# A change to a kernel

A Trainium2 kernel in raw Bass. Each change is traced through the code before it is run; then its result is given, and at the end why.

## The inputs

From the reference program:

~~~python
D_MODEL = 1024
BATCH = 1
SEQ = 1024
DEPTH = 1
N_HEADS = 8
HEAD_DIM = 64
V_HEAD_DIM = 2 * HEAD_DIM
ATTN_QK_WIDTH = 2 * N_HEADS * HEAD_DIM
ATTN_V_WIDTH = N_HEADS * V_HEAD_DIM
Q_BLOCK = 128
POOL_WINDOWS = (2, 4, 8, 16)
POOL_GROUPS = len(POOL_WINDOWS)
POOL_GROUP_DIM = 128
POOL_WIDTH = POOL_GROUPS * POOL_GROUP_DIM
N_BRANCHES = 2
IN_WIDTH = 2 * ATTN_QK_WIDTH + ATTN_V_WIDTH + POOL_WIDTH + N_BRANCHES * D_MODEL
PEER_HEADS = 8
PEER_KEYS = 128
PEER_EXPERTS = PEER_KEYS * PEER_KEYS
PEER_QUERY_DIM = 256
PEER_HALF = PEER_QUERY_DIM // 2
PEER_TOPK = 16
PEER_CHUNK = 128
DN_ALPHA = (2.0 * DEPTH) ** 0.25
DN_BETA = (8.0 * DEPTH) ** -0.25
LN_EPS = 1e-5
kernel_name = "hybrid_diffattn_pool_peer_deepnorm"
_drawn_inputs = setup_inputs
def setup_inputs(seed: int = 0) -> dict:
    key = jax.random.key(seed)
    ks = jax.random.split(key, 22)
    n = lambda k, shape, s: jax.random.normal(k, shape, jnp.float32) * s
    L, D = DEPTH, D_MODEL
    return {
        "x": n(ks[0], (BATCH, SEQ, D), 1.0),
        "w_in": n(ks[1], (L, D, IN_WIDTH), D ** -0.5),
        "b_gate": n(ks[2], (L, N_BRANCHES * D), 0.01),
        "lambda_q1": n(ks[3], (L, HEAD_DIM), 0.1),
        "lambda_k1": n(ks[4], (L, HEAD_DIM), 0.1),
        "lambda_q2": n(ks[5], (L, HEAD_DIM), 0.1),
        "lambda_k2": n(ks[6], (L, HEAD_DIM), 0.1),
        "subln_g": 1.0 + n(ks[7], (L, V_HEAD_DIM), 0.02),
        "w_attn_proj": n(ks[8], (L, ATTN_V_WIDTH, D), ATTN_V_WIDTH ** -0.5 * DN_BETA),
        "pool_w": n(ks[9], (L, POOL_GROUPS, POOL_GROUP_DIM, POOL_GROUP_DIM), POOL_GROUP_DIM ** -0.5),
        "pool_scale": 1.0 + n(ks[10], (L, POOL_WIDTH), 0.02),
        "w_pool_proj": n(ks[11], (L, POOL_WIDTH, D), POOL_WIDTH ** -0.5 * DN_BETA),
        "w_out": n(ks[12], (L, D, D), D ** -0.5 * DN_BETA),
        "ln1_g": 1.0 + n(ks[13], (L, D), 0.02),
        "ln1_b": n(ks[14], (L, D), 0.01),
        "peer_wq": n(ks[15], (L, D, PEER_HEADS * PEER_QUERY_DIM), D ** -0.5),
        "peer_subkeys": n(ks[16], (L, PEER_HEADS, 2, PEER_KEYS, PEER_HALF), PEER_HALF ** -0.5),
        "peer_u": n(ks[17], (L, PEER_EXPERTS, D), D ** -0.5),
        "peer_v": n(ks[18], (L, PEER_EXPERTS, D), DN_BETA),
        "ln2_g": 1.0 + n(ks[19], (L, D), 0.02),
        "ln2_b": n(ks[20], (L, D), 0.01),
    }
def setup_inputs(seed=0):
    import zlib
    import numpy as np
    out = dict(_drawn_inputs(seed))
    spreads = {}
    factors = {'b_gate': 7.396,
     'lambda_q1': 3.446,
     'lambda_k1': 2.922,
     'lambda_q2': 33.45,
     'subln_g': 4.057,
     'pool_scale': 3.931,
     'ln2_g': 8.029,
     'ln2_b': 16.718}
    for name, (base, spread) in spreads.items():
        noise = np.random.default_rng([zlib.crc32(name.encode()), seed]).standard_normal(out[name].shape)
        drawn = base * np.exp(spread * noise) if base else spread * noise
        out[name] = __import__('jax').numpy.asarray(drawn.astype(out[name].dtype))
    for name, factor in factors.items():
        out[name] = (out[name] * factor).astype(out[name].dtype)
    return out
~~~

## The kernel

This version passes the check below. Parts that the changes do not touch are left out, as marked.

~~~python
import itertools
from contextlib import ExitStack
import numpy as np
import concourse.bass as bass
from concourse import mybir
F32 = mybir.dt.float32
I32 = mybir.dt.int32
U32 = mybir.dt.uint32
ACT = mybir.ActivationFunctionType
ALU = mybir.AluOpType
AX = mybir.AxisListType
P = 128
T = 1024
D = 1024
TT = T // P
DC = D // P
HALF = 512
H = 8
DH = 64
DV = 128
PG = 4
WINDOWS = (2, 4, 8, 16)
RH = 8
NK = 128
TOPK = 16
ALPHA = 2.0 ** 0.25
EPS = 1e-5
LAM_INIT = 0.2
SCALE = DH ** -0.5
MASK = -1.0e30
KB = 1024
BASE = 16512
HP = 2 * RH
CAND = TOPK * TOPK
SLOTS = RH * TOPK
RING = 8
GROUP = 2
DIAGS = 4
NEG = -3.0e38
PE_AHEAD = 2
SEARCH_AHEAD = 24
STEPS_AT = [2 if j < 5 else 1 if j < 13 else 0 for j in range(TOPK)]
LATE_STEPS = [3 if 8 <= j < 14 else 0 for j in range(TOPK)]
PAD = 16
CA, CP = H, PG
NP, NGATE = PG, 2 * DC
SBUFS = 4
RAWS = 3
LAST_SLOT = SLOTS * TT
GTS = (2, 3, 3)
NG = len(GTS)
T0S = tuple(sum(GTS[:g]) for g in range(NG))
KTS = tuple(T0S[g] + GTS[g] for g in range(NG))
WS = tuple(P * n for n in GTS)
OLD = tuple(P * n for n in T0S)
NSTEPS = tuple(H * n for n in GTS)
STEP0 = tuple(sum(NSTEPS[:g]) for g in range(NG + 1))
SAVED = KTS[NG - 2]
DIRECT = T0S[:-1]
LOADED = [n for n in range(SAVED) if n not in DIRECT]
GATES_AT = (1,) * (H - 1) + (9,)
SEQ = [("p", i) for i in range(NP)] + [(r, 0) for r in "qkv"]
for _h in range(H):
    SEQ += [(r, _h + 1) for r in "qkv"] if _h + 1 < H else []
    SEQ += [("g", sum(GATES_AT[:_h]) + j) for j in range(GATES_AT[_h])]
UNITS = len(SEQ)
UNIT_OF = {use: i for i, use in enumerate(SEQ)}
FIRST_OF = {"q": 0, "k": H, "v": 2 * H, "p": 3 * H, "g": 3 * H + NP}
STEP = (6, 5, 7)
BRANCH_LEN = (9, 4, 6)
NORM_LEN = (12, 7, 9)
SCORE_TIMES = ((-16, -9, -2, 7, 20, 33, 46, 59, 72), tuple(range(216, 216 + 12 * RH + 1, 12)),
               tuple(range(598, 598 + 16 * RH + 1, 16)))
DRAIN = (19, 23, 26)
T_N = tuple(SCORE_TIMES[g][0] - 15 - NORM_LEN[g] * GTS[g] for g in range(NG))
T_B = tuple(T_N[g] - 3 - BRANCH_LEN[g] * DC for g in range(NG))
T_A = tuple(T_B[g] - DRAIN[g] - STEP[g] * (NSTEPS[g] - 1) for g in range(NG))
FIRST_UNITS = (tuple(T_A[0] - 30 + 4 * i for i in range(7)),
               (-23, -21, -8, -3, -1, 1, 3),
               tuple(T_A[2] - 32 + 4 * i for i in range(7)))
LAST_UNITS = ((0, 2, 5, 7, 10, 12, 15, 17, 20),) + (tuple(range(0, 27, 3)),) * 2
HEAD_UNITS = ((0, 3, 6, 9), (0, 3, 6, 11), (0, 4, 8, 16))
EARLY = T_A[0] + 30
PARKED = (T0S[1] + 1, T0S[1] + 2)
DO_LOGIT = (1, 1, 1)
DO_EXP = (3, 5, 6)
DO_MIX = (5, 7, 8)
DO_TURN = (8, 8, 10)
TURN_LEN = (2, 2, 3)
DO_ACROSS = (9, 9, 11)
DO_VALUES = (11, 12, 16)
DO_OSB = (12, 13, 17)
DO_SQUARE = (13, 14, 18)
DO_ROOT = (15, 16, 20)
DO_OT = (22, 24, 27)
SCORE_GAP = (2, 2, 3)
OSB = (2, 3, 2)
def unit_times(g):
    times = list(FIRST_UNITS[g])
    for h in range(H):
        begin = T_A[g] + STEP[g] * GTS[g] * h
        times += [begin + t for t in (LAST_UNITS[g] if h == H - 1 else HEAD_UNITS[g])]
    return times
UNIT_T = [unit_times(g) for g in range(NG)]
def unit_at(g, i):
    return UNIT_T[g][i]
def evacuated_at(g, i):
    if g == NG - 1 and i < UNITS - GATES_AT[-1]:
        return unit_at(g, i) + 3
    return unit_at(g, i) + (2 if g else 3) + (4 if (g, i) == (1, 1) else 0)
def pooled_at(g, i):
    return unit_at(g, i) + (13 if (g, i) == (1, 1) else 7)
def step_at(g, k):
    return T_A[g] + STEP[g] * k
def branch_at(g, n):
    return T_B[g] + BRANCH_LEN[g] * n
def norm_at(g, n):
    return T_N[g] + NORM_LEN[g] * n
def score_at(g, h):
    return SCORE_TIMES[g][h]
def query_at(g, i):
    begin, end = SCORE_TIMES[g][i // 2:i // 2 + 2]
    return begin + (end - begin) // 2 * (i % 2)
def query_len(g, i):
    begin, end = SCORE_TIMES[g][i // 2:i // 2 + 2]
    return (end - begin) // 2
def tile_of(g, k):
    return T0S[g] + k % GTS[g]
def chunks(g, k):
    keys = (tile_of(g, k) + 1) * P
    return [min(HALF, keys - begin) for begin in range(0, keys, HALF)]
TURNS = [0] + list(itertools.accumulate(len(chunks(g, k)) for g in range(NG) for k in range(NSTEPS[g])))
def turn_no(g, k, c):
    return TURNS[STEP0[g] + k] + c
def score_no(g, k, c, wh):
    return 2 * turn_no(g, k, c) + wh
def pool_steps(g, i):
    return (1 if g in (0, NG - 1) else 2) + (i + 1) + (2 if g == 0 else 0)
POOL_STEPS = [0] + list(itertools.accumulate(pool_steps(g, i) for g in range(NG) for i in range(NP)))
def merged(*streams):
    heads = [[next(stream, None), stream] for stream in streams]
    while True:
        live = [head for head in heads if head[0] is not None]
        if not live:
            return
        head = min(live, key=lambda item: item[0])
        yield head[0]
        head[0] = next(head[1], None)
def woven(stream):
    due = [next(stream, None)]
    def advance(slot):
        while due[0] is not None and due[0] <= slot:
            due[0] = next(stream, None)
    return advance
def all_stages(stage):
    return merged(*(stage(g) for g in range(NG)))
def final_pad(i):
    return 2 - i % 2
def by_vector(t):
    if not 3 <= t % SLOTS < SLOTS - 4:
        return False
    return t % 2 == 1 and t < score_at(NG - 1, RH)
PE_SUMS = list(itertools.accumulate(0 if by_vector(t) else 1 for t in range(LAST_SLOT)))
DVE_SUMS = list(itertools.accumulate(1 if by_vector(t) else 0 for t in range(LAST_SLOT)))
BASED = [n for n in range(TT) if any(by_vector(t) for t in range(SLOTS * n, SLOTS * (n + 1)))]
class Place:
    def __init__(self, nc):
        self.nc = nc
    def __call__(self, name, kib, shape, dtype=F32):
        return self.nc.alloc_sbuf_tensor_at(name, shape, dtype, offset=int(BASE + kib * KB))
def turned_at(g, i):
    return unit_at(g, i) + (4, 3, 5)[g]
def score_chunk_at(g, k, c):
    return step_at(g, k) + SCORE_GAP[g] * c
def lent(slot):
    return slot >= 78 and 14 <= slot % SLOTS < 118
def values_lent(g, k):
    return g > 0 and lent(step_at(g, k) + DO_VALUES[g])
def output_lent(g, k):
    return g > 0 and lent(step_at(g, k) + DO_OT[g])
def scores_behind(g, k):
    at = step_at(g, k) + DO_OT[g]
    return sum(2 for j in range(NSTEPS[g]) for c in range(len(chunks(g, j))) if score_chunk_at(g, j, c) <= at) + score_no(
        g, 0, 0, 0)
def output_behind(g, k):
    at = [j for j in range(NSTEPS[g]) if not output_lent(g, j) and step_at(g, j) + DO_OT[g] < step_at(g, k)]
    return STEP0[g] + at[-1] + 1 if g and at else 0
def last_lent(n, is_lent, offset):
    uses = [STEP0[g] + k for g in range(1, NG) for k in range(NSTEPS[g])
            if is_lent(g, k) and (step_at(g, k) + offset[g]) // SLOTS == n]
    return uses[-1] + 1 if uses else 0
def exponent_at(g):
    begin = TOPK * g - SEARCH_AHEAD + 14
    steps = [step_at(j, k) + DO_EXP[j] for j in range(1, NG) for k in range(NSTEPS[j])]
    return min([slot for slot in steps if begin <= slot < begin + 6], default=begin)
def build(nc, ctx, a, ident, k_scr, v_scr, b_scr, y_scr, s_scr, out):
    at = Place(nc)
    x_raw = [at(f"x{g}", (105, 0, 0)[g], [P, DC, WS[g]]) for g in range(NG)]
    w_raw = [[at(f"w{g}{r}", (113, 12, 12)[g] + 4 * r, [P, DC, P]) for r in range(RAWS)] for g in range(NG)]
    q = [[at(f"q{g}{u}", (125, 24, 42)[g] + u * WS[g] / 256, [P, WS[g]]) for u in range(2)] for g in range(NG)]
    keys = [[at(f"k{g}{u}", (127, 27, 57.5)[g] + u * KTS[g] / 2, [P, KTS[g] * P]) for u in range(2)] for g in range(NG)]
    vals = [[at(f"v{g}{u}", (129, 32, 65.5)[g] + u * KTS[g] / 2, [P, KTS[g], DV]) for u in range(2)] for g in range(NG)]
    vT = [at(f"vT{g}", (131, 37, 45)[g], [P, WS[g]]) for g in range(NG)]
    bias = [at(f"bias{g}", (165, 38.5, 46.5)[g], [P, T]) for g in range(NG)]
    e = [[at(f"e0{u}", 132 + 2 * u, [P, 2, KTS[0] * P]) for u in range(2)], [at("e1", 42.5, [P, 2, KTS[1] * P])] * 2,
         [at("e2", 30, [P, 2, KTS[2] * P])] * 2]
    p_a = [[at(f"a0{u}", 181 + u, [P, KTS[0] * P]) for u in range(2)], [at("a1", 47.5, [P, KTS[1] * P])] * 2,
           [at("a2", 38, [P, KTS[2] * P])] * 2]
    aT = [[at(f"aT0{u}", 183 + u, [P, KTS[0] * P]) for u in range(2)],
          [at(f"aT1{c}", 50 + 2 * c, [P, (HALF, P)[c]]) for c in range(2)],
          [at(f"aT2{c}", 50.5 + 2 * c, [P, HALF]) for c in range(2)]]
    junk = [at(f"junk{g}", (185, 64.5, 103.5)[g], [P, DV]) for g in range(NG)]
    osb_0, osb_1, osb_2 = at("osb0", 206.25, [P, DV]), at("osb1", 206.75, [P, DV]), at("osb2", 65, [P, DV])
    pad = [[at(f"pad{g}{i}", (132, 42.5, 30)[g] + i * (PAD + WS[g]) / 256, [P, PAD + WS[g]]) for i in range(3)]
           for g in range(NG)]
    pw_raw = [at(f"pw{g}", (181, 47.5, 38)[g], [P, PG, P]) for g in range(NG)]
    pm = [at(f"pm{g}", (153, 52.5, 24)[g], [P, PG, WS[g]]) for g in range(NG)]
    o_all = [at(f"o{g}", (157, 68, 73.5)[g], [P, H, WS[g]]) for g in range(NG)]
    gates_0 = at("gates0", 137, [P, NGATE, WS[0]])
    gates_1 = [at("gates1a", 58.5, [P, 4, WS[1]]), at("gates1b", 80, [P, 10, WS[1]]), at("gates1c", 20, [P, 2, WS[1]])]
    gates_2 = [at("gates2a", 54.5, [P, 2, WS[2]]), at("gates2b", 85.5, [P, 12, WS[2]]), at("gates2c", 20, [P, 2, WS[2]])]
    wc = [[at(f"wc0{n}", 24 + 6 * n, [P, CA + CP, P]) for n in range(DC)]]
    wc += [[at(f"wc{g}{r}", ((95, 36), (0, 6))[g - 1][r], [P, CA + CP, P]) for r in range(2)] for g in range(1, NG)]
    wo = [[at(f"wo{g}{c}", (range(105, 137, 4), (0, 4, 8, 12, 16, 24, 28, 32), (12, 16, 30, 34, 38, 57.5, 61.5, 65.5))[g][c],
              [P, D]) for c in range(DC)] for g in range(NG)]
    xs = [at(f"xs{g}", (153, 36, 69.5)[g], [P, D]) for g in range(NG)]
    ytok = [at(f"ytok{u}", 181 + 4 * u, [P, D]) for u in range(2)]
    zn = [ytok, [ytok[0]] + [at(f"zn1{u}", 40 + 4 * u, [P, D]) for u in range(2)],
          [ytok[1]] + [at(f"zn2{u}", 77 + 4 * u, [P, D]) for u in range(2)]]
    gb1 = [at(f"gb1{g}", (189, 68, 0)[g], [P, 2, D]) for g in range(NG)]
    yT = [[at(f"yT{g}{half}", ((74, 78), (52.5, 95), (46.5, 24))[g][half], [P, DC // 2, WS[g]]) for half in range(2)]
          for g in range(NG)]
    wq = [[at(f"wq{g}{r}", ((82, 86), (48, 76), (8, 42))[g][r], [P, D]) for r in range(2)] for g in range(NG)]
    wq_early = [at(f"wq_early{r}", 65 + 4 * r, [P, D]) for r in range(2)]
    kT = [at(f"kT{g}", (90, 80, 85.5)[g], [P, HP, NK]) for g in range(NG)]
    qT = [[at(f"qT{g}{r}", (98, 101, 93.5)[g] + r * WS[g] / 256, [P, WS[g]]) for r in range(2)] for g in range(NG)]
    s_out = [[at(f"s_out{g}{r}", (100, 88)[g] + r * (GTS[g] - 1), [P, GTS[g] - 1, 2 * NK]) for r in range(2)]
             for g in range(NG - 1)]
    s_all = at("s_all", 53, [P, RH, GTS[2], 2 * NK])
    iota = at("iota", 58, [P, T], I32)
    lam_in = at("lam_in", 62, [P, 4, DH])
    lam_t = at("lam_t", 63, [P, 2, DH])
    st_a = at("st_a", 104, [P, 64])
    mx, nmx, den, ssq, rstd_a = st_a[:, 0:4], st_a[:, 4:6], st_a[:, 6:8], st_a[:, 21:23], st_a[:, 23:25]
    rden = [st_a[:, 32 + 2 * i:34 + 2 * i] for i in range(4)]
    ms, mhalf_a, neglam, o_gain, le, lexp, ratio = (st_a[:, 25:27], st_a[:, 13:14], st_a[:, 14:15], st_a[:, 15:16],
                                                 st_a[:, 16:18], st_a[:, 18:20], st_a[:, 20:21])
    tail = at("tail", 104.25, [P, PG, PAD])
    bg = at("bg", 104.5, [P, 2 * DC])
    psc = at("psc", 104.5625, [P, PG])
    count = at("count", 104.625, [P, PAD])
    icount = at("icount", 104.6875, [P, PAD], I32)
    st1 = at("st_c", 104.75, [P, 20])
    stats1, mv1, rstd1, nmr1, var1, mhalf1 = (st1[:, 0:12], st1[:, 12:14], st1[:, 14:15], st1[:, 15:16], st1[:, 16:17],
                                              st1[:, 17:18])
    ring = [at(f"ring{r}", 105 + 8 * r, [P, 2 * D]) for r in range(RING)]
    s = [at(f"s{i}", 169 + i, [P, 2, NK]) for i in range(SBUFS)]
    s2 = at("s2", 173, [P, 2, NK])
    cand = at("cand", 174, [P, CAND])
    cand2 = at("cand2", 175, [P, CAND])
    hot = at("hot", 175, [P, TOPK, TOPK])
    diag = [at(f"diag{i}", 176 + 0.5 * i, [P, P]) for i in range(DIAGS)]
    best = at("best", 178, [P, RH, TOPK])
    gate = at("gate", 178.5, [P, RH, TOPK])
    idx = at("idx", 179, [P, SLOTS], U32)
    dot = at("dot", 179.5, [P, SLOTS])
    gel = at("gel", 180, [P, SLOTS])
    coef = at("coef", 180.5, [P, SLOTS])
    z = [at(f"z_e{i}", 189 + 4 * i, [P, D]) for i in range(2)]
    gb = at("gb_e", 197, [P, 2, D])
    top = at("top", 205, [P, 2, TOPK])
    topi = at("topi", 205.125, [P, 2, TOPK], U32)
    topf = at("topf", 205.25, [P, 2, TOPK])
    ab = at("ab", 205.375, [P, 2, TOPK], U32)
    abf = at("abf", 205.5, [P, 2, TOPK])
    rc = at("rc", 205.625, [P, 2, TOPK])
    besti = at("besti", 205.75, [P, TOPK], U32)
    i16 = at("i16", 205.8125, [P, TOPK])
    i16_raw = at("i16_raw", 205.875, [P, TOPK], I32)
    esum = at("esum", 206, [P, RH])
    st = at("st_e", 206.125, [P, 20])
    stats, mv, rstd, nmr, var, mhalf = (st[:, 0:12], st[:, 12:14], st[:, 14:15], st[:, 15:16], st[:, 16:17],
                                        st[:, 17:18])
    ps = [ctx.enter_context(nc.psum_tensor(f"w_ps{i}", [P, HALF], F32)) for i in range(4)]
    o_ps = [[ctx.enter_context(nc.psum_tensor(f"r_o{u}{half}", [P, HALF], F32)) for half in range(2)] for u in range(2)]
    def gate_at(g, j):
        if g == 0:
            return gates_0[:, j]
        part = (gates_1, gates_2)[g - 1]
        first = (4, 2)[g - 1]
        if j < first:
            return part[0][:, j]
        return part[1][:, j - first] if j < NGATE - 2 else part[2][:, j - NGATE + 2]
    def unit_bank(g, i):
        return ps[i % 2] if g == 0 else ps[0]
    def pool_bank(g, i):
        return ps[2 + i % 2] if g == 0 else ps[3]
    def score_bank(g, wh):
        return o_ps[0][wh] if g == 0 else ps[1 + wh]
    def turn_bank(g, k):
        return ps[2 + k % 2] if g == 0 else ps[3]
    def value_bank(g, k):
        if values_lent(g, k):
            return o_ps[((step_at(g, k) + DO_VALUES[g]) // SLOTS + 1) % 2][0]
        return o_ps[1][0] if g == 0 else ps[3]
    def out_bank(g, k):
        if output_lent(g, k):
            return o_ps[((step_at(g, k) + DO_OT[g]) // SLOTS + 1) % 2][1]
        return o_ps[1][1] if g == 0 else ps[2]
    def branch_bank(g, n, which):
        return o_ps[n % 2][which] if g == 0 else ps[2 * (n % 2) + which]
    def mix_bank(g, half):
        return o_ps[0][half] if g == 0 else ps[half]
    def flip_bank(g, half):
        return o_ps[1][half] if g == 0 else ps[2 + half]
    def query_bank(g):
        return o_ps[1][0] if g == 0 else ps[1]
    def compare_bank(g):
        return o_ps[1][1] if g == 0 else ps[2]
    def sem(name):
        return ctx.enter_context(nc.semaphore("r_" + name))
# ... lines 322 to 361 left out
    def osb_of(g, k):
        return (osb_0, osb_1, osb_2)[k % OSB[g]]
    def y_of(n):
        if n < T0S[2]:
            return ytok[n % 2]
        return zn[2][n - T0S[2]]
    def branch_weights(g, n):
        return wc[0][n] if g == 0 else wc[g][n % 2]
    def query_weights(g, hp):
        return wq_early[hp - 2] if g == 0 and hp in (2, 3) else wq[g][hp % 2]
    def query_count(g, hp):
        return 16 * (hp // 2 + (0 if hp >= 4 else 1)) if g == 0 else 16 * (HP // 2 * g + hp // 2)
    @block.sync
    def _(sp):
        def units(g):
            for i in range(UNITS):
                if i < RAWS:
                    yield (T_A[0] - 60 + (2 if i else 0), EARLY + 1, norm_at(1, GTS[1]) + 9)[g]
                    if g == NG - 1 and i == 0:
                        sp.wait_ge(mixed, 2 * KTS[g - 1])
                else:
                    yield unit_at(g, i - RAWS) + 3
                    sp.wait_ge(unit, UNITS * g + i - RAWS + 1)
                kind, j = SEQ[i]
                sp.dma_start(w_raw[g][i % RAWS][:], a["w_in"][FIRST_OF[kind] + j]).then_inc(w_in[g][i % RAWS], 16)
# ... lines 387 to 414 left out
        def keys_out(g):
            old = slice(OLD[g], OLD[g] + WS[g])
            for h in range(H):
                count = H * g + h
                yield unit_at(g, UNIT_OF["v", h]) + 6
                sp.wait_ge(evac, UNITS * g + UNIT_OF["k", h] + 1)
                sp.dma_start(k_scr[h, :, old], keys[g][h % 2][:, old]).then_inc(k_saved[h % 2], 16)
                sp.wait_ge(v_copied, count + 1)
                sp.dma_start(v_scr[h, :, T0S[g]:KTS[g]], vals[g][h % 2][:, T0S[g]:KTS[g]]).then_inc(v_saved[h % 2], 16)
        def keys_back(g):
            for h in range(H):
                yield step_at(g, GTS[g] * h - 3) if h > 1 else (0, branch_at(0, DC) + 3, score_at(1, RH) + 1)[g]
                if h == 0 and g == 1:
                    sp.wait_ge(merge_done, DC)
                elif h == 0:
                    sp.wait_ge(q_unit, HP * g)
                if h >= 2:
                    k = GTS[g] * (h - 1) - 1
                    sp.wait_ge(s_ready, score_no(g, k, len(chunks(g, k)) - 1, 1) + 1)
                sp.wait_ge(k_saved[h % 2], 16 * (H // 2 * (g - 1) + h // 2 + 1))
                sp.dma_start(keys[g][h % 2][:, 0:OLD[g]], k_scr[h, :, 0:OLD[g]]).then_inc(k_back[h % 2], 16)
        def values_back(g):
            for h in range(H):
                yield step_at(g, GTS[g] * (h - 1)) + 8 if h > 1 else (0, branch_at(0, DC) + 3, score_at(1, RH) + 1)[g]
                if h == 0 and g == 1:
                    sp.wait_ge(merge_done, DC)
                elif h == 0:
                    sp.wait_ge(q_unit, HP * g)
                if h >= 2:
                    sp.wait_ge(o_done, STEP0[g] + GTS[g] * (h - 1))
                sp.wait_ge(v_saved[h % 2], 16 * (H // 2 * (g - 1) + h // 2 + 1))
                sp.dma_start(vals[g][h % 2][:, 0:T0S[g]], v_scr[h, :, 0:T0S[g]]).then_inc(v_back[h % 2], 16)
        def load_branch(g, n):
            if n >= 2:
                sp.wait_ge(c_unit, 2 * (DC * g + n) - 2)
            sp.dma_start(wc[g][n % 2][:], a["w_branch"][n]).then_inc(c_in[n % 2], 16)
        def load_query(g, hp):
            if g == 0 and hp in (2, 3):
                return
            if hp >= 2:
                sp.wait_ge(q_unit, HP * g + hp - (3 if g == 0 and hp in (4, 5) else 1))
            sp.dma_start(wq[g][hp % 2][:], a["wq"][hp]).then_inc(wq_in[hp % 2], 16)
        def load_keys(g):
            sp.dma_start(kT[g][:], a["keysT"]).then_inc(k_in, 16)
        def rest(g):
# ... lines 460 to 471 left out
            else:
# ... lines 473 to 475 left out
                load_branch(g, 1)
            yield step_at(g, NSTEPS[g] - 1) + DO_VALUES[g] + 1
            sp.wait_ge(unit, UNITS * (g + 1))
            sp.wait_ge(o_done, STEP0[g + 1])
# ... lines 480 to 504 left out
        def first_norm_out():
            for i, t in enumerate(PARKED):
                n = t - T0S[1]
                yield norm_at(1, n + 1) + 11
                sp.wait_ge(y1_ready, t + 1)
                sp.dma_start(y_scr[i], zn[1][n][:]).then_inc(y1_out, 16)
        def scoring(g):
            for i in range(HP):
                yield query_at(g, i) + query_len(g, i)
                if i + 2 < HP:
                    load_query(g, i + 2)
        def scores_out(g):
            rows = slice(T0S[g] + 1, KTS[g])
            for h in range(RH):
                yield score_at(g, h + 1) + 3
                sp.wait_ge(s_copied, HP * g + 2 * h + 2)
                sp.dma_start(s_scr[h, :, rows], s_out[g][h % 2][:]).then_inc(s_stored[h % 2], 16)
        def stage(g):
            parts = [units(g), tokens(g), rest(g), scoring(g)]
            if g < NG - 1:
                parts += [keys_out(g), scores_out(g)]
            if g:
                parts += [keys_back(g), values_back(g)]
            if g == 1:
                parts.append(first_norm_out())
            return merged(*parts)
        def search_in(k):
            n, h = k // RH, k % RH
            if n not in LOADED:
                return
            sp.wait_ge(s_used, k - SBUFS + 1)
            sp.wait_ge(s_stored[h % 2], 16 * (RH // 2 * (0 if n < KTS[0] else 1) + h // 2 + 1))
            sp.dma_start(s[k % SBUFS][:], s_scr[h, :, n]).then_inc(s_in[k % SBUFS], 16)
        def tokens_in(n):
            i = PARKED.index(n)
            sp.wait_ge(joined, 2 * n - 2)
            sp.wait_ge(y1_out, 16 * (i + 1))
            sp.dma_start(ytok[n % 2][:], y_scr[i]).then_inc(y_in[i], 16)
        def store(n):
            sp.wait_ge(ready, n + 1)
            sp.dma_start(out[n], z[n % 2][:]).then_inc(stored[n % 2], 16)
# ... lines 546 to 560 left out
    def _(pool):
# ... lines 562 to 579 left out
        def roots(g):
            for k in range(NSTEPS[g]):
                m = STEP0[g] + k
                yield step_at(g, k) + DO_ROOT[g]
                pool.wait_ge(ssq_ready, m + 1)
                own = slice(m % 2, m % 2 + 1)
                nc.gpsimd.tensor_scalar(ms[:, own], ssq[:, own], 1.0 / DV, EPS, ALU.mult, ALU.add).then_inc(root_step, 1)
                pool.wait_ge(root_step, m + 1)
                nc.gpsimd.tensor_tensor(rstd_a[:, own], ms[:, own], mhalf_a, ALU.pow).then_inc(rstd_a_ready, 1)
                pool.wait_ge(rstd_a_ready, m + 1)
                nc.gpsimd.tensor_scalar(osb_of(g, k)[:], osb_of(g, k)[:], rstd_a[:, own], None, ALU.mult).then_inc(on_ready, 1)
        def first_norms(g):
            for n in range(GTS[g]):
                t = T0S[g] + n
                yield norm_at(g, n + 1) + 6
                pool.wait_ge(stat1, 4 * t + 4)
                if t:
                    pool.wait_ge(zn_ready, t)
                nc.gpsimd.tensor_tensor(rstd1, var1, mhalf1, ALU.pow).then_inc(rstd1_ready, 1)
        def stage(g):
            return merged(roots(g), first_norms(g))
        def root(n):
            pool.wait_ge(stat_step, 4 * n + 4)
            nc.gpsimd.tensor_tensor(rstd, var, mhalf, ALU.pow).then_inc(rstd_ready, 1)
# ... lines 604 to 624 left out
    def _(act):
# ... lines 626 to 653 left out
        def values_in(g, i):
            h = SEQ[i][1]
            act.wait_ge(v_turned, H * g + h + 1)
            if h >= 2:
                act.wait_ge(o_done, STEP0[g] + GTS[g] * (h - 1))
                if g < NG - 1:
                    act.wait_ge(v_saved[h % 2], 16 * (H // 2 * g + h // 2))
            nc.scalar.activation(vals[g][h % 2][:, T0S[g]:KTS[g]],
                                 unit_bank(g, i)[:, 0:WS[g]].rearrange("p (t d) -> p t d", t=GTS[g]),
                                 ACT.Copy).then_inc(v_copied, 1)
        def units(g):
            for i in range(UNITS):
                yield evacuated_at(g, i)
                if g == 0 and SEQ[i] == ("g", 0):
                    act.wait_ge(bg_halved, 1)
                act.wait_ge(unit, UNITS * g + i + 1)
                evacuate(g, i)
                if SEQ[i][0] == "v":
                    yield turned_at(g, i) + (2 if g == NG - 1 else 1)
                    values_in(g, i)
        def pooling(g):
            for i in range(NP):
                yield pooled_at(g, i) + 1
                act.wait_ge(pm_unit, NP * g + i + 1)
                nc.scalar.activation(pm[g][:, i], pool_bank(g, i)[:, 0:WS[g]], ACT.Copy,
                                     scale=psc[:, i:i + 1]).then_inc(pm_scaled, 1)
        def exponents(g):
            for k in range(NSTEPS[g]):
                m = STEP0[g] + k
                n = (tile_of(g, k) + 1) * P
                yield step_at(g, k) + DO_EXP[g]
                act.wait_ge(mx_ready, m + 1)
                for wh in range(2):
                    nc.scalar.activation(e[g][k % 2][:, wh, 0:n], e[g][k % 2][:, wh, 0:n], ACT.Exp,
                                         bias=nmx[:, wh:wh + 1], accum_out=den[:, wh:wh + 1]).then_inc(e_ready, 1)
        def turned_out(g):
            for k in range(NSTEPS[g]):
                m = STEP0[g] + k
                for c, n in enumerate(chunks(g, k)):
                    yield step_at(g, k) + DO_ACROSS[g] + TURN_LEN[g] * c
                    act.wait_ge(a_turned, turn_no(g, k, c) + 1)
                    if g == 0 and k >= 2:
                        act.wait_ge(o_done, m - 1)
                    elif g:
                        act.wait_ge(o_done, m)
                    nc.scalar.activation(aT[g][c if g else k % 2][:, 0:n], turn_bank(g, k)[:, 0:n],
                                         ACT.Copy).then_inc(aT_copied, 1)
        def transposed(g):
            for k in range(NSTEPS[g]):
                m = STEP0[g] + k
                h, j = k // GTS[g], k % GTS[g]
                yield step_at(g, k) + DO_OT[g] + 1
                act.wait_ge(on_turned, m + 1)
                if g == 1 and k == 0:
                    act.wait_ge(q_unit, 4)
                if g == 1 and k == GTS[g] * 4:
                    act.wait_ge(q_unit, HP * g)
                nc.scalar.activation(o_all[g][:, h, j * P:(j + 1) * P], out_bank(g, k)[:, 0:P], ACT.Copy,
                                     scale=o_gain).then_inc(o_ready, 1)
        def head_norm(g):
            for k in range(NSTEPS[g]):
                m = STEP0[g] + k
                yield step_at(g, k) + DO_SQUARE[g]
                act.wait_ge(o_copied, m + 1)
                if m >= 2:
                    act.wait_ge(root_step, m - 1)
                nc.scalar.activation(junk[g][:], osb_of(g, k)[:], ACT.Square,
                                     accum_out=ssq[:, m % 2:m % 2 + 1]).then_inc(ssq_ready, 1)
        def first_norms(g):
            for n in range(GTS[g]):
                t = T0S[g] + n
                yield norm_at(g, n + 1) + 9
                act.wait_ge(nmr1_ready, t + 1)
                nc.scalar.activation(zn[g][n][:], zn[g][n][:], ACT.Identity, scale=rstd1,
                                     bias=nmr1).then_inc(zn_ready, 1)
        def flipped(g):
            for n in range(GTS[g]):
                t = T0S[g] + n
                yield norm_at(g, n + 1) + 14
                for half in range(2):
                    act.wait_ge(tr_ready, 2 * t + half + 1)
                    nc.scalar.activation(yT[g][half][:, :, n * P:(n + 1) * P],
                                         flip_bank(g, half)[:].rearrange("p (c t) -> p c t", c=DC // 2),
                                         ACT.Copy).then_inc(tr_copied, 1)
        def queries(g):
            for i in range(HP):
                hp = HP * g + i
                yield query_at(g, i) + query_len(g, i)
                act.wait_ge(q_unit, hp + 1)
                if i >= 2:
                    act.wait_ge(scored, hp - 1)
                nc.scalar.activation(qT[g][i % 2][:], query_bank(g)[:, 0:WS[g]], ACT.Copy).then_inc(q_copied, 1)
# ... lines 746 to 766 left out
        def stage(g):
            return merged(units(g), pooling(g), turned_out(g), transposed(g), exponents(g), head_norm(g), first_norms(g),
                          flipped(g), queries(g), scores_out(g))
        def exponent(g):
            h = g % RH
            act.wait_ge(exp_in, g + 1)
            nc.scalar.activation(gate[:, h, :], gate[:, h, :], ACT.Exp,
                                 accum_out=esum[:, h:h + 1]).then_inc(exp_out, 1)
        def shares():
            for g in range(1, RH * TT):
                yield exponent_at(g)
                exponent(g)
        def normalize(n):
            act.wait_ge(nmr_ready, n + 1)
            nc.scalar.activation(z[n % 2][:], z[n % 2][:], ACT.Identity, scale=rstd, bias=nmr).then_inc(yn_ready, 1)
        def coefficients(n, slot):
            t = SLOTS * n + slot
            h = slot // TOPK
            act.wait_ge(dotted, t + GROUP)
            if slot % TOPK == 0:
                act.wait_ge(gate_ready, t // TOPK + 1)
            nc.scalar.activation(gel[:, slot:slot + GROUP], dot[:, slot:slot + GROUP], ACT.Gelu).then_inc(gelu_out, 1)
            act.wait_ge(gelu_out, t // GROUP + 1)
            for j in range(GROUP):
                e_ = slot % TOPK + j
                nc.scalar.activation(coef[:, slot + j:slot + j + 1], gel[:, slot + j:slot + j + 1], ACT.Copy,
                                     scale=gate[:, h, e_:e_ + 1]).then_inc(coef_ready, 1)
            for j in range(GROUP):
                if by_vector(t + j):
                    continue
# ... lines 797 to 815 left out
        for n in range(TT):
            for slot in range(0, SLOTS, GROUP):
                coefficients(n, slot)
                if n and slot == 20:
                    normalize(n - 1)
                advance(SLOTS * n + slot + GROUP)
        normalize(TT - 1)
    @block.vector
    def _(dve):
        spread_i = i16[:].unsqueeze(1).to_broadcast([P, TOPK, TOPK])
        PER = 17
        def setup():
            dve.wait_ge(lam_loaded, 16 * 5)
            for i in range(2):
                nc.vector.tensor_tensor_reduce(lam_t[:, i, :], lam_in[:, 2 * i, :], lam_in[:, 2 * i + 1, :], 1.0, 0.0,
                                               ALU.mult, ALU.add, le[:, i:i + 1]).then_inc(lam_step, 1)
            nc.vector.tensor_scalar(o_gain, o_gain, 1.0 - LAM_INIT, None, ALU.mult).then_inc(lam_step, 1)
# ... lines 833 to 855 left out
                def then(ins):
                    ins.then_inc(p_step, 1)
                    steps[0] += 1
                    return steps[0]
# ... lines 860 to 938 left out
        def outputs(g):
            for k in range(NSTEPS[g]):
                m = STEP0[g] + k
                yield step_at(g, k) + DO_OSB[g]
                dve.wait_ge(o_done, m + 1)
                if k >= OSB[g]:
                    dve.wait_ge(on_turned, m - OSB[g] + 1)
                elif m:
                    dve.wait_ge(on_turned, STEP0[g])
                nc.vector.tensor_scalar(osb_of(g, k)[:], value_bank(g, k)[:, 0:DV], rden[m % 4][:, 0:1], None,
                                        ALU.mult).then_inc(o_copied, 1)
# ... lines 950 to 1007 left out
        def stage(g):
            return merged(pooling(g), logits(g), outputs(g), branches(g), residuals(g), first_norms(g))
        def scores_of(k):
            n, h = k // RH, k % RH
            if n in DIRECT:
                dve.wait_ge(s_direct, HP * DIRECT.index(n) + 2 * h + 2)
            elif n in LOADED:
                use = sum(1 for j in range(k) if j // RH in LOADED and j % SBUFS == k % SBUFS)
                dve.wait_ge(s_in[k % SBUFS], 16 * (use + 1))
            else:
                dve.wait_ge(s_copied, HP * (NG - 1) + 2 * h + 2)
                return s_all[:, h, n - SAVED].rearrange("p (a b) -> p a b", a=2)
            return s[k % SBUFS]
# ... lines 1021 to 1023 left out
            def seal(ins):
                ins.then_inc(step, 1)
                return next(steps)
# ... lines 1027 to 1096 left out
        def invert(g):
            h = g % RH
            dve.wait_ge(exp_out, g + 1)
            nc.vector.reciprocal(esum[:, h:h + 1], esum[:, h:h + 1]).then_inc(inverted, 1)
        def share(g):
            h = g % RH
            dve.wait_ge(inverted, g + 1)
            nc.vector.tensor_scalar(gate[:, h, :], gate[:, h, :], esum[:, h:h + 1], None,
                                    ALU.mult).then_inc(gate_ready, 1)
        def join(n, half):
            if half == 0:
                dve.wait_ge(summed, PE_SUMS[SLOTS * (n + 1) - 1])
                if n >= 2 and n not in BASED:
                    dve.wait_ge(stored[n % 2], 16 * (n // 2))
            cols = slice(half * HALF, (half + 1) * HALF)
            if n in BASED:
                dve.wait_ge(vsummed, DVE_SUMS[SLOTS * (n + 1) - 1])
                nc.vector.tensor_tensor(z[n % 2][:, cols], z[n % 2][:, cols], o_ps[n % 2][half][:], ALU.add).then_inc(joined, 1)
                return
            nc.vector.scalar_tensor_tensor(z[n % 2][:, cols], y_of(n)[:, cols], ALPHA, o_ps[n % 2][half][:],
                                           ALU.mult, ALU.add).then_inc(joined, 1)
        def lay_base(n):
            if n >= 2:
                dve.wait_ge(stored[n % 2], 16 * (n // 2))
            nc.vector.tensor_scalar(z[n % 2][:], y_of(n)[:], ALPHA, None, ALU.mult).then_inc(z_based, 1)
        def add_row(t):
            n, slot = t // SLOTS, t % SLOTS
            dve.wait_ge(coef_ready, t + 1)
            dve.wait_ge(z_based, BASED.index(n) + 1)
            if DVE_SUMS[t] > 1:
                dve.wait_ge(vsummed, DVE_SUMS[t] - 1)
            nc.vector.scalar_tensor_tensor(z[n % 2][:], ring[t % RING][:, D:], coef[:, slot:slot + 1], z[n % 2][:],
                                           ALU.mult, ALU.add).then_inc(vsummed, 1)
        def spreads(n, half):
            dve.wait_ge(joined, 2 * n + half + 1)
            nc.vector.bn_stats(stats[:, 6 * half:6 * half + 6],
                               z[n % 2][:, half * HALF:(half + 1) * HALF]).then_inc(stat_step, 1)
        def moments(n):
            dve.wait_ge(stat_step, 4 * n + 2)
            nc.vector.bn_aggr(mv, stats).then_inc(stat_step, 1)
        def variance(n):
            dve.wait_ge(stat_step, 4 * n + 3)
            nc.vector.tensor_scalar(var, mv[:, 1:2], EPS, None, ALU.add).then_inc(stat_step, 1)
        def shift(n):
            dve.wait_ge(rstd_ready, n + 1)
            nc.vector.tensor_scalar(nmr, mv[:, 0:1], rstd, -1.0, ALU.mult, ALU.mult).then_inc(nmr_ready, 1)
        def gain(n):
            dve.wait_ge(yn_ready, n + 1)
            nc.vector.tensor_tensor(z[n % 2][:], z[n % 2][:], gb[:, 0], ALU.mult).then_inc(scaled, 1)
        def offset(n):
            dve.wait_ge(scaled, n + 1)
            nc.vector.tensor_tensor(z[n % 2][:], z[n % 2][:], gb[:, 1], ALU.add).then_inc(ready, 1)
# ... lines 1149 to 1163 left out
        def product(n, slot):
            t = SLOTS * n + slot
            r = t % RING
            dve.wait_ge(row_in[r], 16 * (t // RING + 1))
            nc.vector.tensor_tensor_reduce(ring[r][:, 0:D], ring[r][:, 0:D], y_of(n)[:], 1.0, 0.0, ALU.mult,
                                           ALU.add, dot[:, slot:slot + 1]).then_inc(dotted, 1)
# ... lines 1170 to 1208 left out
    def _(pe):
# ... lines 1210 to 1298 left out
        def bank_free(slot):
            if slot < SLOTS:
                pe.wait_ge(s_copied, HP)
            else:
                pe.wait_ge(joined, 2 * (slot // SLOTS))
        def values(g):
            for k in range(NSTEPS[g]):
                m = STEP0[g] + k
                h = k // GTS[g]
                yield step_at(g, k) + DO_VALUES[g]
                pe.wait_ge(aT_copied, turn_no(g, k + 1, 0) if k + 1 < NSTEPS[g] else TURNS[STEP0[g + 1]])
                pe.wait_ge(v_copied, H * g + h + 1)
# ... lines 1311 to 1314 left out
                if values_lent(g, k):
                    bank_free(step_at(g, k) + DO_VALUES[g])
                blocks = tile_of(g, k) + 1
                for b in range(blocks):
# ... lines 1319 to 1323 left out
        def outs(g):
            for k in range(NSTEPS[g]):
                m = STEP0[g] + k
                yield step_at(g, k) + DO_OT[g]
                pe.wait_ge(on_ready, m + 1)
                if k:
                    pe.wait_ge(o_ready, m)
                if output_lent(g, k):
                    bank_free(step_at(g, k) + DO_OT[g])
                elif g:
                    pe.wait_ge(logit_done, scores_behind(g, k))
                nc.tensor.transpose(out_bank(g, k)[:, 0:P], osb_of(g, k)[:], ident[:]).then_inc(on_turned, 1)
# ... lines 1336 to 1410 left out
        def compares(g):
            for i in range(HP):
                hp = HP * g + i
                yield query_at(g, i) + query_len(g, i) + 1
                pe.wait_ge(q_copied, hp + 1)
                if i:
                    pe.wait_ge(s_copied, hp)
                for j in range(GTS[g]):
                    ins = nc.tensor.matmul(compare_bank(g)[:, j * NK:(j + 1) * NK], qT[g][i % 2][:, j * P:(j + 1) * P],
                                           kT[g][:, i, :], start=True, stop=True)
                ins.then_inc(scored, 1)
        def stage(g):
            return merged(units(g), pooling(g), scores(g), turns(g), values(g), outs(g), branches(g), mixes(g), flips(g),
                          queries(g), compares(g))
        def spread(n, slot):
# ... lines 1426 to 1432 left out
            if slot == 0 and n:
                if last_lent(n - 1, values_lent, DO_VALUES):
                    pe.wait_ge(o_copied, last_lent(n - 1, values_lent, DO_VALUES))
                if last_lent(n - 1, output_lent, DO_OT):
                    pe.wait_ge(o_ready, last_lent(n - 1, output_lent, DO_OT))
            for half in range(2):
                ins = nc.tensor.matmul(o_ps[n % 2][half][:], diag[(u - 1) % DIAGS][:],
# ... lines 1440 to 1449 left out
def program(nc, a, out):
    at = Place(nc)
    k_scr = nc.dram_tensor("k_scr", (H, P, SAVED * P), F32).ap()
    v_scr = nc.dram_tensor("v_scr", (H, P, SAVED, DV), F32).ap()
    b_scr = nc.dram_tensor("b_scr", (P, T), F32).ap()
    y_scr = nc.dram_tensor("y_scr", (len(PARKED), P, D), F32).ap()
    s_scr = nc.dram_tensor("s_scr", (RH, P, SAVED, 2 * NK), F32).ap()
    ident = at("ident", 207.25, [P, P])
    with ExitStack() as ctx:
        build(nc, ctx, a, ident, k_scr, v_scr, b_scr, y_scr, s_scr,
              out[0].rearrange("(n p) d -> n p d", p=P))
def kernel(**inputs):
# ... lines 1462 to 1482 left out
    aps = {k: nc.dram_tensor(k, v.shape, F32, kind="ExternalInput").ap() for k, v in arrays.items()}
    out = nc.dram_tensor("out", (1, T, D), F32, kind="ExternalOutput").ap()
# ... lines 1485 to 1487 left out
~~~

## The check

Each version is built for the chip and then run in the instruction-level simulator with its race detector on. The run must end, and the outputs must be finite and agree with the reference within bounds. A version can fail by a data race, a semaphore race, a deadlock, NaN or inf, wrong values, a read of memory that it has not written, or a refusal by the build. The simulator fills memory that was never written with NaN and refuses most reads of bytes that still belong to an earlier tile.

## Change 1, to the kernel above

~~~diff
--- before.py
+++ after.py
@@ -71,7 +71,7 @@
 NORM_LEN = (12, 7, 9)
 SCORE_TIMES = ((-16, -9, -2, 7, 20, 33, 46, 59, 72), tuple(range(216, 216 + 12 * RH + 1, 12)),
                tuple(range(598, 598 + 16 * RH + 1, 16)))
-DRAIN = (19, 23, 26)
+DRAIN = (19, 23, 28)
 T_N = tuple(SCORE_TIMES[g][0] - 15 - NORM_LEN[g] * GTS[g] for g in range(NG))
 T_B = tuple(T_N[g] - 3 - BRANCH_LEN[g] * DC for g in range(NG))
 T_A = tuple(T_B[g] - DRAIN[g] - STEP[g] * (NSTEPS[g] - 1) for g in range(NG))
@@ -87,12 +87,12 @@
 DO_MIX = (5, 7, 8)
 DO_TURN = (8, 8, 10)
 TURN_LEN = (2, 2, 3)
-DO_ACROSS = (9, 9, 11)
-DO_VALUES = (11, 12, 16)
-DO_OSB = (12, 13, 17)
-DO_SQUARE = (13, 14, 18)
-DO_ROOT = (15, 16, 20)
-DO_OT = (22, 24, 27)
+DO_ACROSS = (9, 9, 12)
+DO_VALUES = (11, 12, 17)
+DO_OSB = (12, 13, 19)
+DO_SQUARE = (13, 14, 20)
+DO_ROOT = (15, 16, 22)
+DO_OT = (22, 24, 29)
 SCORE_GAP = (2, 2, 3)
 OSB = (2, 3, 2)
 def unit_times(g):
~~~

### Trace

1. The diff in order.
 - `DRAIN` for g=2 goes 26 to 28. It feeds `T_A[2]`, and so every step time and unit time of the last group.
 - `DO_ACROSS` 11 to 12 and `DO_VALUES` 16 to 17 (g=2): PE value matmuls and ACT copies into `aT`, bank `ps[3]` or a lent `o_ps`.
 - `DO_OSB` 17 to 19, `DO_SQUARE` 18 to 20, `DO_ROOT` 20 to 22: DVE, ACT and Pool, `osb`, `ssq`.
 - `DO_OT` 27 to 29: PE transposes, bank `ps[2]` or lent `o_ps`; also the helpers `output_lent`, `scores_behind`, `output_behind`.
 No buffer, shape or semaphore is added.

2. Absolute times. `GTS = (2, 3, 3)`, `NSTEPS[2]` = 24. `T_N[2]` = 598-15-27 = 556; `T_B[2]` = 556-3-48 = 505; `T_A[2]` = 505-28-161 = 316, formerly 318. So step k sits at 316+7k.
 - Scores and logits come 2 slots earlier, and turns too: 326+7k instead of 328+7k.
 - Across: 328+7k instead of 329+7k. Values: 333+7k instead of 334+7k.
 - OSB 335+7k, square 336+7k, root 338+7k, outs 345+7k: all unchanged.
 The last out is at 345+161 = 506 and its ACT copy at 507, as before, against `T_B[2]` = 505, also as before. The handover to the branches keeps its place.

3. OSB, square and root. Their absolute times are fixed and their mutual order is fixed. Ring of two `osb_of(g, k)`: `outputs` at k waits `on_turned >= m - 1`, that is, the transpose of k-2, at 345+7(k-2) = 331+7k, before 335+7k. Square waits `o_copied`, root waits `ssq_ready`. This closes.

4. Which values are lent. `lent` needs slot % 128 in 14..117. Values k at 333+7k: k=0 gives 77, k=5 gives 368, remainder 112, lent; k=6 gives 375, remainder 119; k=7 gives 382, remainder 126; k=8 gives 389, remainder 5; k=9 gives 396, remainder 12: not lent; k=10 gives 403, remainder 19, lent; k=23 gives 494, remainder 110, lent. The old times gave 376, 383, 390, 397, the same set. So for k=6..9, `value_bank` returns `ps[3]`, which is also `turn_bank` of every step of g=2.

5. Order of turns and values on PE. Relative to step k, values k is at 17. Turn chunk 0 of step k+1 is at 7+10 = 17, taking the turn times from `DO_TURN` and `TURN_LEN`, as the ACT side does with `DO_ACROSS`; the yield line in `turns` is left out. Formerly values was at 16, one slot ahead. Now they tie. `merged` takes `min(live, key=lambda item: item[0])`, which keeps the first of equals, and the PE `stage` list reads `scores(g), turns(g), values(g), outs(g)`. So turn (k+1, chunk 0) is now put in the PE queue ahead of values k. In g=1, values is at 12 and the next turn at 5+8 = 13: still the old order.

6. Can turn (7, chunk 0) go ahead of values 6? Both use `ps[3]`. The waits of `turns` are partly left out, so the surrounding printed waits have to settle it. In the old order turn 7 overwrote `ps[3]` after values 6, whose result DVE reads in `outputs`. DVE runs the mix of step 7 at offset 8 (DO_MIX), and `outputs` of step 6 at 17-7 = 10, hence later; so readiness of the mixed probabilities does not imply `o_copied` for step 6. The out of step 6 is later still. The passing kernel therefore needed PE to wait for `o_copied` through step 6 (count 40+7 = 47) before that turn. With that wait, PE stands on `o_copied >= 47`, which needs `outputs` 6, which does `dve.wait_ge(o_done, m + 1)`, signalled by values 6, now behind the stopped turn in the same queue. That is a cycle.

7. Does the cycle vanish if the hidden wait has another form? Suppose turn 7 chunk 0 does run first. Its result must leave `ps[3]` through ACT: `elif g:` `act.wait_ge(o_done, m)` with m=47, which needs values 0..6 of the group done. So ACT cannot copy turn 7 before values 6. But values 6 must write `ps[3]`, columns 0..127, on top of the uncopied turn. If values waits for the bank, it waits for `aT_copied` of turn 7 and the cycle returns. The printed wait, `turn_no(g, k + 1, 0)`, covers only the chunks of step 6; with nothing more, values 6 would destroy the transposed probabilities. No arrangement of the unseen lines makes steps 6 to 9 right in this order.

8. Lent steps, k=0..5. Values go to `o_ps`, so turn (k+1) ahead of values k need not conflict on the bank. If the hidden wait is unconditional, the stop comes already at turn 1, at slot 333; if it is conditional on lending, at slot 375. The kind is the same.

9. Scores and outs on `ps[2]`. Outs j at 29+7j; `output_behind` for step k keeps j with 29+7j < 7k, that is j <= k-5, formerly j <= k-4 (27 < 28). Not lent: 345+7j gives j=5 (380, remainder 124), 6, 7, and 23. Scores of step 9: chunk 0 at 379, chunk 1 at 382, after outs 5 at 380. `output_behind(2, 9)` now excludes j=5, so, if `scores` relies on that helper, chunk 1 may write `ps[2]` while ACT copies out 5. The use of the helper is in lines left out. The Trainium skill's PSUM page says that a TensorE write and a ScalarE read of one bank and quadrant at once raise a collision, so this would be a real race. It lies at slot 382, after the stop at 375.

10. Scores chunk 1 of step k+2 at 14+3 = 17 also ties with values k and now precedes it. Its banks are `ps[1]` and `ps[2]`, not `ps[3]`, and logits 2 slots early wait on no value, as far as printed lines show.

11. Weighing. The certain fault is the order of turn 7 and values 6 on the TensorE queue: the Trainium skill's TensorE page has matmuls keep program order, only weight loads moving ahead, so values 6 cannot slip past a waiting turn. The bank guard the passing order required then waits on an instruction behind itself. The possible `ps[2]` race is later. Forecast: a hang, PE on the bank wait, DVE on `o_done`, ACT on `o_done`.

Verdict before the run: it deadlocks (chance of passing: 5 in 100).

### Result

The version deadlocked.

~~~text
DeadlockException: Deadlock detected!
simulate(): machine quiescent with 5 timeline(s) still parked — deadlock:
  Core 0: PE waits for DVE, DVE waits for PE.
  Core 0: PE is stuck at I-24373 (EventSemaphore, just before kernel.py:1296): r_o_copied (Sem153) is 46 and must be >= 47. DVE I-16148 (TensorScalarPtr, kernel.py:948) would add 1, but comes 1 instruction after I-16147, where DVE is stuck; 17 more instructions would add to it.
  Core 0: DVE is stuck at I-16147 (EventSemaphore, just before kernel.py:948): r_o_done (Sem152) is 46 and must be >= 47. PE I-24387 (Matmult, kernel.py:1320) would add 1, but comes 12 instructions after I-24373, where PE is stuck; 17 more instructions would add to it.
  Core 0: ACT is stuck at I-8400 (EventSemaphore, just before kernel.py:699): r_a_turned (Sem150) is 62 and must be >= 63. PE I-24377 (Matmult, kernel.py:1296) would add 1, but comes 4 instructions after I-24373, where PE is stuck; 33 more instructions would add to it.
  Core 0: PL is stuck at I-2889 (RegisterMove, just before kernel.py:617): r_summed (Sem222) is 194 and must be >= 195. PE I-24390 (Matmult, kernel.py:1439) would add 1, but comes 14 instructions after I-24373, where PE is stuck; 482 more instructions would add to it.
  Core 0: SP is stuck at I-843 (DMACopy, kernel.py:386): r_unit (Sem131) is 107 and must be >= 108. PE I-24415 (Matmult, kernel.py:1232) would add 1, but comes 33 instructions after I-24373, where PE is stuck; 24 more instructions would add to it.
~~~

## Trying a fix

Steps 5 and 6 found it. PE parks on `r_o_copied` 46 of 47 ahead of turn 7 (m = 47); DVE parks on `r_o_done` 46 of 47, which values 6 would raise 12 instructions after PE's stop. `DO_VALUES` 17 set it off. Step 9's `ps[2]` exposure needs mending too: `DO_OT` 29 falls inside two score chunks.

~~~diff
--- before.py
+++ after.py
@@ -93,5 +93,5 @@
 DO_SQUARE = (13, 14, 20)
 DO_ROOT = (15, 16, 22)
-DO_OT = (22, 24, 29)
+DO_OT = (22, 24, 27)
 SCORE_GAP = (2, 2, 3)
 OSB = (2, 3, 2)
@@ -1421,5 +1421,5 @@
                 ins.then_inc(scored, 1)
         def stage(g):
-            return merged(units(g), pooling(g), scores(g), turns(g), values(g), outs(g), branches(g), mixes(g), flips(g),
+            return merged(units(g), pooling(g), scores(g), values(g), turns(g), outs(g), branches(g), mixes(g), flips(g),
                           queries(g), compares(g))
         def spread(n, slot):
~~~

At the tie, values k now precedes turn k+1; groups 0 and 1 have no such tie. With outs at 27, out j again precedes both score chunks of step j+4, so `output_behind` counts it. Outs run at 343+7j; unlent ones remain j = 5, 6, 7 and 23, and the last ACT copy is at 505. The main risk is the root-to-out distance, five slots instead of seven, with Pool's left-out waits likely to leave room. Chance of passing: 77 in 100.

The patched version passed the check.

The run confirms that the deadlock is gone in the simulator (not run on a chip). Putting `values(g)` ahead of `turns(g)` cures the fault and adds no wait. The patch gives up the later `DO_OT`: outs go from 345+7j to 343+7j. That hunk guesses at how the left-out `scores` uses `output_behind`; no run had the other hunk without it, so the need for it is unproven.

## Why change 1 failed

Equal slots are ordered by `merged`, whose `min(live, key=lambda item: item[0])` keeps the first of equals, hence by the PE `stage` list. Before the change, values at 16 stood one slot ahead of the next turn, so the list order of the two had no effect. The order decides once values and turns share `ps[3]`, as for k = 6..9. The code's waits decide the case, and a chip would hang on the same cycle (not run).

The trace in hindsight. The forecast was right, and for the right cause. Step 5 decided it; steps 6 and 7 closed the cycle, though the `o_copied` wait was inferred from left-out `turns` lines. The message confirms that wait.

False is step 11, "ACT on `o_done`": ACT stands on `a_turned`, 62 against 63, which its code waits for first.

The doubt in step 8 is settled: the run reached values 5 (`r_o_done` 46), so the stop came at the first step of the last group whose values are not lent. Step 9's `ps[2]` race rested on left-out `scores`, and the run stopped before it could show. In the patched version scores 9 begins at 379, after out 5 at 378, and `output_behind` counts that out, so that order is absent there.

To carry over. When a change to a schedule table makes two streams of one engine tie or trade places, settle the new order (a tie by the rule of the merge), then check in every bank case whether the instruction now in front waits, directly or through other engines, on the one now behind it.
